# A change to a kernel

A Trainium2 kernel in Tile. Each change is traced through the code before it is run; then its result is given, and at the end why.

## The inputs

From the reference program:

~~~python
D_MODEL = 1024
BATCH = 1
SEQ = 256
DEPTH = 2
N_MIXERS = 3
BLOCK = 128
EPS = 1e-6
NEG = -1e30
SB_HEADS = 16
SB_HEAD_DIM = 64
DIL_GROUPS = ((128, 1), (512, 4), (2048, 16))
DIL_HEADS = 8
DIL_HEAD_DIM = 64
N_BUCKETS = 32
BUCKET_MAX_DIST = 2048
MLA_HEADS = 16
MLA_Q_RANK = 384
MLA_KV_RANK = 256
MLA_NOPE = 64
MLA_ROPE = 32
MLA_V = 64
ROPE_THETA = 10000.0
D_FF = 2816
CONV_W = 3
GRID_W = 64
CTX_LEN = 256
BRANCH_W = 512
NA_HEADS = 8
NA_DH = BRANCH_W // NA_HEADS
NA_WIN_R = 8
NA_WIN_C = 16
DA_HEADS = 4
DA_DH = 64
DA_VD = 2 * DA_DH
DA_QK = DA_HEADS * 2 * DA_DH
GM_GROUPS = 4
GM_CHUNK = 128
GM_GW = BRANCH_W // GM_GROUPS
N_BRANCH = 3
N_EXPERTS = 16
EC_CAPACITY = 2
EXPERT_FF = 1024
Q_BLOCK = 128
ROPE_AXIS = DA_DH // 2
N_MOD = 6
KV_SIZES = (BRANCH_W, BRANCH_W, DA_QK, DA_HEADS * DA_VD)
Q_SIZES = (BRANCH_W, DA_QK, BRANCH_W, BRANCH_W, N_BRANCH * D_MODEL)
KV_COLS = sum(KV_SIZES)
PROJ_COLS = KV_COLS + sum(Q_SIZES)
_drawn_inputs = setup_inputs
def setup_inputs(seed=0):
    out = dict(first_inputs(seed))
    for name, value in second_inputs(seed + 1).items():
        if name != "x":
            out[name + "_2"] = value
    return out
def setup_inputs(seed=0):
    import zlib
    import numpy as np
    out = dict(_drawn_inputs(seed))
    spreads = {}
    factors = {'b_ada_2': 4.487,
     'g_norm1_2': 6.529,
     'g_norm2_2': 8.0,
     'na_rpb_2': 8.0,
     'da_lam_q1_2': 8.0,
     'da_lam_k1_2': 8.0,
     'da_lam_q2_2': 8.0,
     'da_lam_k2_2': 8.0,
     'da_subln_g_2': 8.0,
     'gm_ln_g_2': 8.0,
     'gm_ln_b_2': 8.0,
     'gm_b_s_2': 7.076}
    for name, (base, spread) in spreads.items():
        noise = np.random.default_rng([zlib.crc32(name.encode()), seed]).standard_normal(out[name].shape)
        drawn = base * np.exp(spread * noise) if base else spread * noise
        out[name] = jnp.asarray(drawn.astype(out[name].dtype))
    for name, factor in factors.items():
        out[name] = (out[name] * factor).astype(out[name].dtype)
    return out
~~~

## The kernel

This version passes the check below. Parts that the changes do not touch are left out, as marked.

~~~python
import math
from contextlib import ExitStack
import numpy as np
import concourse.bass as bass
from concourse import mybir
from concourse._compat import with_exitstack
from concourse.masks import make_identity
F32 = mybir.dt.float32
F32R = mybir.dt.float32r
U32 = mybir.dt.uint32
AF = mybir.ActivationFunctionType
ALU = mybir.AluOpType
# ... lines 13 to 15 left out
D = 1024
# ... lines 17 to 59 left out
def model(ctx, tc, I, out):
    nc = tc.nc
    act, dve, pool_e, pe = nc.scalar, nc.vector, nc.gpsimd, nc.tensor
# ... lines 63 to 69 stand in the diff
        return psum.tile([128, 512], F32, name=name, tag="ps")
    def mm3(o, s, m, start, stop):
        pe.matmul(o, s[0], m[0], start=start, stop=False, skip_group_check=True)
        pe.matmul(o, s[0], m[1], start=False, stop=False, skip_group_check=True)
# ... lines 74 to 82 stand in the diff
        dims[-1] = [-step, n]
        return bass.AP(tensor=a.tensor, offset=a.offset + step * (n - 1), ap=dims)
    class Cat:
        def __init__(self, parts, n=4):
            self.parts, self.n = parts, n
        def __getitem__(self, ix):
            k = ix[1]
            if isinstance(k, slice):
                p, k = k.start // self.n, slice(k.start % self.n, (k.stop - 1) % self.n + 1)
            else:
                p, k = k // self.n, k % self.n
            return self.parts[p][(ix[0], k) + tuple(ix[2:])]
    class Flat:
        def __init__(self, parts, c):
            self.parts, self.c = parts, c
        def __getitem__(self, ix):
            _, k, cs = ix if len(ix) == 3 else (*ix, slice(0, self.c))
            a, b = k * self.c + cs.start, k * self.c + cs.stop
            return self.parts[a // 512][:, a % 512:(b - 1) % 512 + 1]
    class Ring:
        def __init__(self, stack, name, n, nh, order=None):
            if order is None:
                self.ps = [opool(stack, name, bufs=n, reuse_waits="tile")]
            else:
                ps = [opool(stack, f"{name}_{i}", reuse_waits="tile") for i in range(n)]
                self.ps = [ps[i] for i in order]
            self.at = 0
            self.h = opool(stack, name + "h", bufs=4 * nh, reuse_waits="tile") if nh else None
        def load(self, src, k, c):
            w = self.ps[self.at % len(self.ps)].tile([128, 2048], F32, name="w", tag="w8")
            self.at += 1
# ... lines 114 to 124 stand in the diff
            f = v.rearrange("p k c -> p (k c)")
            his, los = [], []
            for i in range(4):
                part = f[:, i * 512:i * 512 + 512]
                hi = p.tile([128, 512], F32R, name="wh", tag="wh")
                act.activation(hi, part, AF.Copy)
                lo = p.tile([128, 512], F32R, name="wl", tag="wl")
                dve.tensor_tensor(lo, part, hi.bitcast(F32), op=ALU.subtract)
                his.append(hi)
                los.append(lo)
# ... lines 135 to 140 stand in the diff
    sth = ExitStack()
    st1 = ExitStack()
    ring = Ring(sth, "rA", 3, 2)
    ring0 = ring.ps[0]
    ring.ps = [ring0, ring0, ring0, opool(st1, "rA3", reuse_waits="tile")]
    np_ = opool(st1, "np", reuse_waits="tile")
    st2 = ExitStack()
    ring.ps += [opool(st2, "rA4", reuse_waits="tile"), opool(st2, "rA5", reuse_waits="tile")]
# ... lines 149 to 151 left out
    ident = per.tile([128, 128], F32, name="ident")
# ... lines 153 to 155 left out
    cols = per.tile([128, 128], F32, name="cols")
    cw = [np_.tile([128, 176], F32, name=f"cw{l}") for l in range(2)]
    scT = per.tile([128, 8, 32], F32, name="scT")
    neglam = [per.tile([128, 1], F32, name=f"nl{l}") for l in range(2)]
    gsub = per.tile([128, 2], F32, name="gsub")
    modT = [per.tile([128, 3, 4, 4, 2], F32, name=f"modT{l}") for l in range(2)]
    gtr = [per.tile([128, 512], F32, name=f"gtr{l}") for l in range(2)]
    Amod = [[[per.tile([128, 8], F32, name=f"A{l}{s}{n}") for n in range(2)] for s in range(2)] for l in range(2)]
    rpbr = dram.tile([1, 7568], F32, name="rpbr")
    fdist = dram.tile([24, 384], F32, name="fdist")
# ... lines 166 to 181 stand in the diff
            pool_e.memset(scT, 0.0)
            act.activation(scT[:, :, 0:2], cols[:, 96:112].rearrange("p (r k) -> p k r", r=2), AF.Silu)
            for l in range(2):
                dve.tensor_scalar(gsub[:, l:l + 1], cols[:, 112 + l:113 + l], 1.0 - LAM_INIT[l], None, op0=ALU.mult)
# ... lines 186 to 237 left out
    def weave(*lists, then=None):
        at = [0] * len(lists)
# ... lines 240 to 242 left out
        for _ in range(sum(len(x) for x in lists)):
# ... lines 244 to 299 left out
    def hl_tile(p, tag, n, w, bufs=1):
# ... lines 301 to 304 left out
            return hl_tile(p[0], "hT", 4, S)
# ... lines 306 to 308 left out
        return tuple(Cat(x) for x in zip(hT_part(p, 0), hT_part(p, 1)))
    def norm_T(sp, x, xn, h, A=None, B=None, g=None, ny=None):
        run(norm_units(sp, x, xn, h, A, B, g, ny))
    def norm_units(sp, x, xn, h, A=None, B=None, g=None, ny=None, alone=False):
        def turned(t, c):
            def f():
                ts = slice(t * 128, t * 128 + 128)
# ... lines 316 to 341 left out
        dve.tensor_tensor(lo, src, hi.bitcast(F32), op=ALU.subtract)
    def u_projT(ring, src, h, evac):
        st = {}
# ... lines 345 to 376 left out
    def u_out(ring, src, kt, lhs, acc, last=2, fine=False):
# ... lines 378 to 382 left out
        def mk(ks, ts, ns=None):
# ... lines 384 to 401 left out
    def bcast_row(p, src, n, tag, bufs=1):
# ... lines 403 to 417 left out
        h = hl_tile(np_, "hT", 8, S)
        norm_T(np_, xr, xn, h, g=gb)
        return h, bcast_row(np_, I["norm_gains"][l, n + 1], D, "gb", 2)
    def u_mod(ring, l, g):
        st = {}
        def first():
            st["b"] = bank("b")
            mt = st["mt"] = per.tile([128, 512], F32, name="mt", tag="mt", bufs=1)
# ... lines 426 to 430 left out
        def part(k0):
            def f():
                if k0 == 0:
                    first()
                for k in range(k0, k0 + 2):
                    w = ring.load(I["w_ada_2"][l][k * 128:(k + 1) * 128, g * 2048:(g + 1) * 2048], 1, 2048)
                    for j in range(4):
                        pe.matmul(st["b"][32 * j:32 * j + 32], scT[:, k], w[:, 0, j * 512:j * 512 + 512], start=k == 0,
                                  stop=k == 7, skip_group_check=True)
            return f
        def fin():
            mt = st["mt"]
# ... lines 443 to 449 stand in the diff
            if g == 2:
                act.activation(gtr[l][64:128], mt[64:128], AF.Copy)
            for (gg, j0, n) in ((0, 2, 0), (2, 0, 1)):
# ... lines 453 to 476 left out
    def ev_copy(dst, scale=1.0):
# ... lines 478 to 481 left out
    def stick_breaking(l):
        with ExitStack() as st:
            h, gb = first_norm(l, 0)
            ap = opool(st, "sb", reuse_waits="tile")
# ... lines 486 to 502 left out
            def zz(p):
                def f():
# ... lines 505 to 509 left out
                    for j in range(2):
                        r = slice(64 * j, 64 * j + 64)
                        pe.matmul(bb[j][:, 256:384], kT[r, p, 128:256], qT[r, p, 128:256], start=True, stop=True,
                                  skip_group_check=True)
# ... lines 514 to 556 left out
            zp = opool(st, "sbz", reuse_waits="tile")
# ... lines 558 to 564 left out
            oT += hl_tile(np_, "hT", 8, S)
# ... lines 566 to 573 left out
    def softmax(sp, src, dst, ndim=2, scaled=True):
        nm = sp.tile([128, 1], F32, name="nm", tag="nm", bufs=6)
        dve.tensor_reduce(nm, src, axis=AX.XY if ndim == 3 else AX.X, op=ALU.max, negate=True)
        sm = sp.tile([128, 1], F32, name="sm", tag="sm", bufs=6)
        act.activation(dst, src, AF.Exp, bias=nm, accum_out=sm)
# ... lines 579 to 583 left out
    def dilated(l):
        with ExitStack() as st:
            h, gb = first_norm(l, 0)
            ap = opool(st, "dl", reuse_waits="tile")
# ... lines 588 to 591 left out
            def qk(pp):
                def tiles():
# ... lines 594 to 606 left out
            def ss(hd):
                pp, p2, j = hd // 4, hd // 2 % 2, hd % 2
                def f():
                    qT, kT, tb = QK[pp]
                    r = slice(64 * j, 64 * j + 64)
                    P = PP[hd] = [ap.tile([128, 3, 128], F32, name="P0", tag="P0", bufs=2),
                                  ap.tile([128, 3, 256], F32, name="P1", tag="P1", bufs=2)]
                    b0, b1, b2 = bank("b"), bank("b"), bank("b")
# ... lines 615 to 626 left out
            def tt(hd):
                def f():
                    P = PP[hd]
# ... lines 630 to 640 left out
            def av(p):
                def f():
                    b = bank("b")
                    for g in range(3):
                        for j in range(2):
# ... lines 646 to 649 left out
                            pe.matmul(o[:, 128:256], v[:, g, 1, hc], pt[:, g, 256:384], start=False, stop=g == 2,
                                      skip_group_check=True)
                    if p == 2:
                        oT.append(hl_tile(np_, "hT", 8, S))
# ... lines 654 to 678 left out
    def conv_ffn(l, mid=None):
        with ExitStack() as st:
            hv_ = opool(st, "hv", bufs=8, reuse_waits="tile")
            hd_ = opool(st, "hd", bufs=4, reuse_waits="tile")
            h, gb = first_norm(l, 2)
            ap = opool(st, "ff", reuse_waits="tile")
# ... lines 685 to 687 left out
            def up(ch):
# ... lines 689 to 692 left out
                for f2 in range(2):
# ... lines 694 to 696 left out
                    for i, w in enumerate((wg, wv)):
                        ps = b[:, i * 256:i * 256 + 256]
                        for k in range(8):
                            mm3(ps, sub(w, slice(None), k, slice(f2 * 128, f2 * 128 + 128)), sub(h, slice(None), k), k == 0, k == 7)
                    for i in range(2):
                        ps = b[:, i * 256:i * 256 + 256]
# ... lines 703 to 744 left out
    ring.ps, ring.at = [ring.ps[i % 6] for i in range(ring.at, ring.at + 6) if i % 6 < 4], 0
    late = opool(ctx, "late", side="right")
    xc = late.tile([128, 2, D], F32, name="xc", tag="w8")
    nc.sync.dma_start(xc, I["ctx_2"].rearrange("b (t p) d -> p (b t) d", p=128))
    iota_f = late.tile([128, 512], F32, name="iota_f")
# ... lines 750 to 757 stand in the diff
    pool_e.iota(tokid, pattern=[[128, 2]], base=0, channel_multiplier=1, allow_small_or_imprecise_dtypes=True)
    ones16 = late.tile([16, 128], F32R, name="ones16")
    dve.tensor_scalar(ones16, ident[:16, :], 0.0, 1.0, op0=ALU.mult, op1=ALU.add)
    sh, sh1 = ExitStack(), ExitStack()
    def hps():
        p = opool(sh1, "hp1", reuse_waits="tile", side="right")
        return opool(sh, "hp", reuse_waits="tile", side="right"), p
    hp = hps()
# ... lines 766 to 772 left out
    ring.ps = [ring0]
    X = (xr, xc)
    RT = {}
    def u_route(l, s, sp, half, pieces):
        st = {"r": {}, "h2": {}, "b": {}}
# ... lines 778 to 791 left out
        def sq(t, i):
            def f():
# ... lines 794 to 804 left out
                if i == n - 1:
                    pool_e.tensor_scalar(ss[t][:, 3:4], ss[t][:, i - 1:i], ss[t][:, i:i + 1], EPS, op0=ALU.add, op1=ALU.add)
                    st["r"][t] = rpow(late, ss[t][:, 3:4])
            return f
        def tr(t, i, on_act):
            def f():
                c = pieces[t][i]
# ... lines 812 to 820 stand in the diff
                    dve.tensor_copy(dst, b)
            return f
        def logits(t, i):
            def f():
# ... lines 825 to 831 stand in the diff
            def f():
                if t == 0:
                    st["aff"] = late.tile([128, 2, 16], F32, name="aff", tag="aff")
                aff = st["aff"][:, t]
                dve.scalar_tensor_tensor(aff, st["b"][t][:, 0:16], st["r"][t], BW, op0=ALU.mult, op1=ALU.add)
                mx = late.tile([128, 1], F32, name="mx", tag="mx", bufs=2)
                dve.tensor_reduce(mx, aff, axis=AX.X, op=ALU.max, negate=True)
                sm = late.tile([128, 1], F32, name="smx", tag="smx", bufs=2)
# ... lines 840 to 870 left out
        st = {}
# ... lines 872 to 881 left out
    def u_pieces(s, r, hp, tmp=None):
        xs = {}
        def at(t, n):
# ... lines 885 to 887 left out
        def hi(t, n):
            def f():
                x, h, _ = at(t, n)
# ... lines 891 to 906 left out
        if tmp is not None:
            return xs, [slow(*i) for i in tn]
        return xs, [hi(*i) for i in tn], [lo(*i) for i in tn]
    def u_gather(l, s, xs, engines):
        banks = {}
        def mm(c):
            def f():
# ... lines 914 to 920 stand in the diff
                to = xs["to"](c)
                bv = banks[c].rearrange("p (g e c) -> p g e c", e=to.shape[2], c=32)
                if engines[c % 2] is act:
                    act.activation(to, bv, AF.Identity, scale=Amod[l][s][1][:, c:c + 1], bias=shiftcol(l, s, 1, c))
                else:
                    dve.tensor_scalar(to, bv, Amod[l][s][1][:, c:c + 1], shiftcol(l, s, 1, c), op0=ALU.mult, op1=ALU.add)
            return f
        return [mm(c) for c in range(8)], [ev(c) for c in range(8)]
    def attn_streams(l, hp, tail, ring0=None):
        win = I["w_in_2"][l]
        with ExitStack() as st0:
            if l == 0:
                W8 = opool(st0, "qk", reuse_waits="tile").tile([128, 2, 4, S], F32R, name="qk")
# ... lines 934 to 942 left out
            ep = opool(st0, "ea", reuse_waits="tile")
            wsT = ep.tile([128, 512 + (64, 1088)[l]], F32, name="wsT")[:, :512]
            ring = ring0 or Ring(st0, f"rB{l}", 3, 2)
            sa = opool(st0, "sa", reuse_waits="tile")
            sb = opool(st0, "sb", reuse_waits="tile")
            ap = opool(st0, "at", reuse_waits="tile")
            NS = 5
            NP = 7
# ... lines 951 to 965 left out
            def g_rope(parts, h):
                out, last = [], None
                for k, col, scale in parts:
                    for i in range(2):
# ... lines 970 to 973 left out
                        def fin(st=st, k=k, i=i):
                            raw = st["raw"]
                            b2 = bank("b")
# ... lines 977 to 983 left out
                        last = fin
# ... lines 985 to 1033 left out
            def scores(b, slot, t, nk):
                w, ts = W8[:, slot], slice(t * 128, t * 128 + 128)
# ... lines 1036 to 1038 left out
            def na_units(isx, qT, ks, vs, y):
# ... lines 1040 to 1069 left out
                def tt(hd):
                    def f():
                        P = PP[hd]
# ... lines 1073 to 1103 left out
            def da_units(qT, ks, vs, y):
                nk = len(ks)
                w_ = 256 * nk
                PP, OB, AT = {}, {}, {}
# ... lines 1108 to 1110 left out
                def ss(u):
                    hd, t = divmod(u, 2)
                    def f():
                        P, R = [], []
# ... lines 1115 to 1128 left out
                def ta(u):
                    hd, t = divmod(u, 2)
                    def f():
# ... lines 1132 to 1136 left out
                        at = AT[u] = ap.tile([128, 512], F32, name="aT", tag="P", bufs=NP)
                        act.activation(at[:, :w_], b[:, :w_], AF.Copy)
                    return f
                def av(u):
                    hd, t = divmod(u, 2)
                    def f():
                        at = AT[u]
                        for kt in range(2 * nk):
                            pe.matmul(OB[t][:, hd * 128:hd * 128 + 128], at[:, kt * 128:kt * 128 + 128],
                                      vs[kt // 2][:, kt % 2, hd * 128:hd * 128 + 128], start=kt == 0, stop=kt == 2 * nk - 1,
                                      skip_group_check=True)
# ... lines 1148 to 1236 left out
            def stream(s, h, start, fill, nxt=None, before_out=None):
                between = []
                isx = s == 0
                if isx:
# ... lines 1241 to 1243 left out
                    ks, vs = [kvc[0], kx], [kvc[1], vx]
                else:
                    g1 = g_k(kvc[0], KA, h) + g_v(kvc[1], VA, h)
                    ks, vs = [kvc[0]], [kvc[1]]
# ... lines 1248 to 1265 left out
                yb = []
# ... lines 1267 to 1348 left out
            if l == 0:
# ... lines 1350 to 1352 left out
                xs = {}
                def ctx_pieces():
# ... lines 1355 to 1357 left out
                    xs["G"] = gp.tile([128, 2, 512], F32R, name="G", tag="G")
# ... lines 1359 to 1367 left out
            else:
                W8 = late.tile([128, 2, 4, S], F32R, name="qk", tag="w8")
# ... lines 1370 to 1373 left out
                return stream(0, hx, [], u_mod(ring, 1, 2)), None
    def moe(l, ss, hp, sh, r, tail, ctx=None):
        ns = len(ss)
# ... lines 1377 to 1391 stand in the diff
            rg = mo.tile([128, 32], F32, name="rg")
            def rowsel(sel, p0):
                sv = sel.rearrange("p (r s c) -> p r s c", r=rep, s=ns)
                for s in range(ns):
                    dve.tensor_copy(sv[:, :, s], ident[:, p0 + s:p0 + s + 1, None].to_broadcast([128, rep, 32]))
            rst = ExitStack()
            rp = opool(rst, "rt", reuse_waits="tile", side="right")
            sel16 = rp.tile([16, 2 * ns, rep, ns, 32], F32, name="sel16")
            pool_e.memset(sel16, 0.0)
            def sel(s):
                si = ss.index(s)
                val, ixf = RT[s]
                dve.tensor_scalar(sel16[:, si, :, si], ixf[:, None, :].to_broadcast([16, rep, 32]), float(256 * si), None,
# ... lines 1405 to 1433 stand in the diff
            hb0 = [bank("h") for _ in range(4 if ns == 2 else 1)]
            if ns == 2:
                ctx["to"] = lambda c: xin[:, :, c, :, 1]
                gc, ec = ctx["gather"]
                run([u for c in range(2, 6) for u in (ec[c - 2], gc[c])])
            run(px[:2])
            if ns == 2:
                run([ec[4], gc[6], ec[5], gc[7], ec[6], ec[7]])
            xs["G"] = (ctx["gp"] if ctx else rp).tile([128, 2, 512], F32R, name="G", tag="G")
            oh = u_onehot(0, lambda: per.tile([128, 512], F32R, name="bd", tag="mt", bufs=1), xs["G"])
            run([oh[0], pl[0], oh[1], pl[1], oh[2]])
# ... lines 1445 to 1459 stand in the diff
            for i in range(2):
                for si in range(ns):
                    pe.matmul(brg[:, 16 * i:16 * i + 16], sel16[:, i * ns + si].rearrange("p r s c -> p (r s c)"),
                              ident[:16, :16], start=si == 0, stop=si == ns - 1, skip_group_check=True)
            if ns == 2:
                for q in range(2):
                    r_ = slice(64 * q, 64 * q + 64)
                    dve.tensor_copy(rg[r_, 0:16].rearrange("p (i g) -> p i g", i=2),
# ... lines 1468 to 1472 left out
            ap = opool(st, "ex", reuse_waits="tile")
            gt = ap.tile([128, D], F32, name="gt")
            def pairs(hb):
                Se, yb, last = {}, {}, {}
                def gated(hb):
                    hd = ap.tile([128, 1024], F32, name="hd", tag="hd")
                    for n in range(2):
                        c = slice(n * 512, n * 512 + 512)
                        act.activation(hd[:, c], hb[n], AF.Silu)
                        dve.tensor_tensor(hd[:, c], hb[2 + n], hd[:, c], op=ALU.mult)
                    return hd
                def turned(p, hd):
                    for n in range(2):
# ... lines 1486 to 1520 stand in the diff
                        dve.tensor_scalar(Se[p], iota_f, rg[:, p:p + 1], None, op0=ALU.is_equal)
                    if i % 2 == 0:
                        yb["g"] = per.tile([128, 512], F32, name="yg", tag="mt", bufs=1)
                    yg = yb["g"]
                    xs_ = slice(i * 256, i * 256 + 256)
                    yh = ap.tile([128, 256], F32R, name="yh", tag="yh", bufs=2)
                    yl = ap.tile([128, 256], F32R, name="yl", tag="yl", bufs=2)
                    dve.scalar_tensor_tensor(yg[:, c_], last[i] if p == 7 else yb[p][n][:, c_], rg[:, 8 + p:9 + p], gt[:, xs_], op0=ALU.mult, op1=ALU.mult)
                    evac_hl(yh, yl, yg[:, c_])
                    for s in reversed(ss):
                        for t in range(2):
# ... lines 1532 to 1534 left out
                            pe.matmul(b[:, :256], lhs, yl, start=False, stop=True)
                            x = X[s][:, t, xs_]
                            dve.tensor_tensor(x, x, b[:, :256], op=ALU.add)
                hd = gated(hb)
# ... lines 1539 to 1545 stand in the diff
                            added(p - 2, i)
                    hd = gated(hb)
                    second(p - 1)
                turned(6, hd)
                added(5, 0)
                added(5, 1)
                added(5, 2)
                added(5, 3)
# ... lines 1554 to 1569 stand in the diff
                for n in range(ns):
                    ns_ = slice(n * 512, n * 512 + 512)
                    act.activation(hd[64:128, ns_], hb[n][0:64], AF.Silu)
                    dve.tensor_tensor(hd[64:128, ns_], hb[n][64:128], hd[64:128, ns_], op=ALU.mult)
                return hd
            def second_product(e, hd):
                w2 = I["w_e2_2"][l, e]
                Se = ap.tile([128, 256 * ns], F32R, name="Se", tag="Se", bufs=1)
                dve.tensor_scalar(Se, iota_f[:, :256 * ns], rg[:, e:e + 1], None, op0=ALU.is_equal)
# ... lines 1579 to 1617 stand in the diff
                        c_ = slice(c, c + 256)
# ... lines 1619 to 1625 stand in the diff
                            for t in range(2):
                                b = bank("b")
                                lhs = Se[:, s * 256 + t * 128:s * 256 + t * 128 + 128]
                                pe.matmul(b[:, :256], lhs, yh, start=True, stop=False)
                                pe.matmul(b[:, :256], lhs, yl, start=False, stop=True)
                                x = X[s][:, t, xs_]
                                dve.tensor_tensor(x, x, b[:, :256], op=ALU.add)
            gate_rows(ap, gt, l, 1, rowsel, (lambda: per.tile([128, 512], F32, name="sel", tag="mt", bufs=1)) if ns == 2 else None)
            if ns == 2:
                return pairs(hb0)
            hd = gated(0, hb0)
# ... lines 1637 to 1646 stand in the diff
    tail = ExitStack()
    r, ctx_g = attn_streams(0, hp, tail, ring)
    sth.close()
    moe(0, [0, 1], hp, sh, r, tail, ctx_g)
    sh1.close()
    hp = hps()
    r, _ = attn_streams(1, hp, tail)
# ... lines 1654 to 1668 left out
def kernel(**inputs):
# ... lines 1670 to 1673 left out
    arrays, I = {}, {}
# ... lines 1675 to 1678 left out
    for key, a in arrays.items():
        I[key[3:-5]] = nc.dram_tensor(key, a.shape, mybir.dt.from_np(a.dtype), kind="ExternalInput").ap()
# ... lines 1681 to 1685 left out
~~~

## The check

Each version is built for the chip and then run in the instruction-level simulator with its race detector on. The run must end, and the outputs must be finite and agree with the reference within bounds. A version can fail by a data race, a semaphore race, a deadlock, NaN or inf, wrong values, a read of memory that it has not written, or a refusal by the build. The simulator fills memory that was never written with NaN and refuses most reads of bytes that still belong to an earlier tile. Tile gives a tile its slot at its first write; tiles of one tag take their slots in the order in which the code first writes them, while other ready work may be reordered; a deadlock over slots is found when the kernel is built.

## Change 1, to the kernel above

~~~diff
--- before.py
+++ after.py
@@ -63,7 +63,7 @@
     def opool(stack, name, bufs=1, **kw):
         return stack.enter_context(tc.tile_pool(name=name, bufs=bufs, **kw))
     per = opool(ctx, "per")
-    early = [opool(ctx, f"early{i}", reuse_waits="tile") for i in range(2)]
+    early = opool(ctx, "early", reuse_waits="tile")
     psum = opool(ctx, "psum", bufs=8, space=PSUM)
     dram = opool(ctx, "dram", space=DRAM)
     def bank(name):
@@ -74,9 +74,9 @@
         pe.matmul(o, s[1], m[0], start=False, stop=stop, skip_group_check=True)
     def sub(hl, *ix):
         return hl[0][ix], hl[1][ix]
-    def pair(k, start=0):
-        o = k // 2 * 256 + k % 2 - start
-        return slice(o, o + 255, 2)
+    def quad(k):
+        o = k // 4 * 512 + k % 4
+        return slice(o, o + 509, 4)
     def backwards(a):
         dims = [list(d) for d in a.ap]
         step, n = dims[-1]
@@ -114,11 +114,6 @@
             v = w[:, :k * c].rearrange("p (k c) -> p k c", c=c)
             nc.sync.dma_start(v, src.rearrange("(k p) c -> p k c", p=128))
             return v
-        def load_pairs(self, src):
-            w = self.ps[self.at % len(self.ps)].tile([128, 2048], F32, name="w", tag="w8")
-            self.at += 1
-            nc.sync.dma_start(w, src.rearrange("(p k) c -> p (k c)", k=2))
-            return w.rearrange("p (k c) -> p k c", k=2)
         def split(self, v, p=None):
             p = p or self.h
             c = v.shape[2]
@@ -135,6 +130,57 @@
             return Flat(his, c), Flat(los, c)
         def hl(self, src, k, c, p=None):
             return self.split(self.load(src, k, c), p)
+    class Blocks:
+        def __init__(self, places, first):
+            self.places = [("whole", p) if len(p) == 1 else ("halves", p) for p in places]
+            self.first, self.at, self.tiles = first, 0, {}
+        def halves(self, i):
+            kind, p = self.places[i]
+            if i not in self.tiles:
+                if kind == "whole":
+                    t = p[0].tile([128, 4096], F32, name="w", tag="w16")
+                    self.tiles[i] = [t[:, 0:2048], t[:, 2048:4096], t]
+                else:
+                    self.tiles[i] = [q.tile([128, 2048], F32, name="w", tag="w8") for q in p]
+            return self.tiles[i]
+        def start(self, srcs):
+            assert len(srcs) == self.first and self.at == 0
+            out = [self.halves(i)[:2] for i in range(self.first)]
+            self.at = self.first
+            for j in range(2):
+                for d, src in zip(out, srcs):
+                    nc.sync.dma_start(d[j].rearrange("p (k c) -> p k c", k=2),
+                                      src.rearrange("(p k) c -> p k c", k=4)[:, 2 * j:2 * j + 2])
+            return [self.block(d) for d in out]
+        def block(self, d):
+            return Cat([x.rearrange("p (k c) -> p k c", c=1024) for x in d], 2 if len(d) == 2 else 4)
+        def take(self):
+            n, at, f = len(self.places), self.at, self.first
+            self.at += 1
+            if n <= at < n + f:
+                free = [self.halves(i)[j] for j in range(2) for i in range(f)]
+                return free[2 * (at - n):2 * (at - n) + 2]
+            h = self.halves(at % n)
+            return h[2:] if len(h) == 3 else h
+        def load(self, src):
+            d = self.take()
+            v = src.rearrange("(p k) c -> p k c", k=4)
+            if len(d) == 1:
+                nc.sync.dma_start(d[0], src.rearrange("(p k) c -> p (k c)", k=4))
+            else:
+                for j in range(2):
+                    nc.sync.dma_start(d[j].rearrange("p (k c) -> p k c", k=2), v[:, 2 * j:2 * j + 2])
+            return self.block(d)
+        def load_columns(self, srcs):
+            out, d = [], []
+            for src in srcs:
+                if not d:
+                    t = self.take()
+                    d = [x[:, i:i + 1024] for x in t for i in range(0, x.shape[1], 1024)]
+                w = d.pop(0).rearrange("p (k c) -> p k c", k=4)
+                nc.sync.dma_start(w, src.rearrange("(p k) c -> p k c", k=4))
+                out.append(w)
+            return out
     xr = per.tile([128, 2, D], F32, name="xr")
     for t in range(2):
         nc.sync.dma_start(xr[:, t], I["x"][0, t * 128:t * 128 + 128])
@@ -166,16 +212,16 @@
     b = bank("b")
     nc.sync.dma_start(rows[64:80], I["g_norm1_2"].rearrange("l (c p) -> (l c) p", p=128))
     nc.sync.dma_start(rows[80:96], I["g_norm2_2"].rearrange("l (c p) -> (l c) p", p=128))
-    rows2 = per.tile([128, 512], F32, name="rows2", tag="mt", bufs=1)[0:8, 0:256]
-    nc.sync.dma_start(rows2, I["g_norm2_2"].rearrange("l (i q) -> (l i) q", q=256))
+    rows2 = per.tile([128, 512], F32, name="rows2", tag="mt", bufs=1)[0:4]
+    nc.sync.dma_start(rows2, I["g_norm2_2"].rearrange("l (i q) -> (l i) q", q=512))
     nc.sync.dma_start(rows[96:104], I["c_2"].rearrange("b (c p) -> (b c) p", p=128))
     nc.sync.dma_start(rows[104:112], I["c_ctx_2"].rearrange("(c p) -> c p", p=128))
     nc.sync.dma_start(rows[112:114], I["da_subln_g_2"])
     pe.transpose(b[:, :128], rows, ident)
-    for k in range(2):
-        pe.transpose(b[:, 128 + 8 * k:136 + 8 * k], rows2[:, pair(k)], ident[:8, :8])
+    for k in range(4):
+        pe.transpose(b[:, 128 + 4 * k:132 + 4 * k], rows2[:, quad(k)], ident[:4, :4])
     dve.tensor_copy(cols, b[:, :128])
-    dve.tensor_copy(cols[:, 80:96].rearrange("p (i k) -> p k i", k=2), b[:, 128:144].rearrange("p (k i) -> p k i", k=2))
+    dve.tensor_copy(cols[:, 80:96].rearrange("p (i k) -> p k i", k=4), b[:, 128:144].rearrange("p (k i) -> p k i", k=4))
     def prologue():
         with ExitStack() as st:
             tp = opool(st, "pro", side="right")
@@ -443,7 +489,7 @@
             dve.tensor_tensor(mt, mt, st["b"], op=ALU.add)
             b2 = bank("b")
             for q in range(4):
-                pe.transpose(b2[:, q * 128:q * 128 + 128], mt[:, pair(q) if g else slice(q * 128, q * 128 + 128)], ident)
+                pe.transpose(b2[:, q * 128:q * 128 + 128], mt[:, quad(q) if g else slice(q * 128, q * 128 + 128)], ident)
             dve.tensor_copy(modT[l][:, g], b2.rearrange("p (b j r) -> p b j r", b=4, j=4)[:, :, :, 0:2])
             if g == 1:
                 act.activation(gtr[l][0:64], mt[0:64], AF.Copy)
@@ -750,8 +796,8 @@
     pool_e.iota(iota_f, pattern=[[1, 512]], base=0, channel_multiplier=0, allow_small_or_imprecise_dtypes=True)
     WR = [late.tile([128, 8, 16], F32, name=f"wr{l}") for l in range(2)]
     for l in range(2):
-        nc.sync.dma_start(WR[l].rearrange("p (i k) e -> p i k e", k=2),
-                          I["w_router_2"][l].rearrange("(i p k) e -> p i k e", p=128, k=2))
+        nc.sync.dma_start(WR[l].rearrange("p (i k) e -> p i k e", k=4),
+                          I["w_router_2"][l].rearrange("(i p k) e -> p i k e", p=128, k=4))
     WRA = late.tile([128, 8, 16], F32, name="wra")
     BW = late.tile([128, 16], F32, name="bw")
     tokid = late.tile([128, 2], F32, name="tokid")
@@ -812,9 +858,15 @@
                 b = bank("b")
                 if c.start % 512 == 0:
                     st["h2"][t, c.start // 512] = half()
-                for k in range(c.start // 128, c.stop // 128):
-                    pe.transpose(b[:, k * 128 - c.start:k * 128 - c.start + 128], X[s][:, t, pair(k)], ident)
-                dst, b = st["h2"][t, c.start // 512][:, c.start % 512:(c.stop - 1) % 512 + 1], b[:, :c.stop - c.start]
+                n = (c.stop - c.start) // 4
+                r = slice(c.start % 512 // 4, c.start % 512 // 4 + n)
+                for k in range(4):
+                    o, x = b[r, k * 128:k * 128 + 128], X[s][:, t, c.start + k:c.stop - 3 + k:4]
+                    if r.start:
+                        pe.matmul(o, x, ident, start=True, stop=True, skip_group_check=True)
+                    else:
+                        pe.transpose(o, x, ident)
+                dst, b = st["h2"][t, c.start // 512][r], b[r]
                 if on_act:
                     act.activation(dst, b, AF.Copy)
                 else:
@@ -825,7 +877,7 @@
                 if i == 0:
                     st["b"][t] = bank("b")
                 c = pieces[t][i]
-                for k in range(c.start // 128, c.stop // 128):
+                for k in range(c.start // 512 * 4, c.stop // 512 * 4):
                     pe.matmul(st["b"][t][:, 0:16], st["h2"][t, k // 4][:, k % 4 * 128:k % 4 * 128 + 128], WRA[:, k], start=k == 0, stop=k == 7)
             return f
         def soft(t):
@@ -914,7 +966,7 @@
                 b = banks[c] = bank("b")
                 for t in range(2):
                     for i in range(2):
-                        pe.matmul(b, xs[c // 4][i][:, t, pair(c % 4)], xs["G"][:, t], start=t == 0 and i == 0, stop=t == 1 and i == 1)
+                        pe.matmul(b, xs[c // 4][i][:, t, quad(c % 4)], xs["G"][:, t], start=t == 0 and i == 0, stop=t == 1 and i == 1)
             return f
         def ev(c):
             def f():
@@ -1377,15 +1429,13 @@
         rep = 4 // ns
         M = 32 * ns
         with ExitStack() as st:
+            nb = 7 if ns == 2 else 8
+            ps = [opool(st, f"rE{l}_{i}", reuse_waits="tile") for i in range(nb + ns - 1)]
             if ns == 2:
-                ring = Ring(st, f"rE{l}", 15, 0, [8, 9, 10, 11, 12, 13, 14, 0, 3, 1, 2, 4, 5, 6, 7])
-                ring.ps.append(hp[1])
-                ring.ps[0:0] = early
+                places = [[early]] + [[ps[i]] for i in (4, 5, 6, 0, 1, 2, 3)] + [[ps[7], hp[1]]]
             else:
-                ring = Ring(st, f"rE{l}", 17, 0, [0, 1, 2, 3, 4, 12, 13, 6, 5, 7, 8, 10, 9, 11, 14, 15, 16])
-                ring.ps[0:0] = [late]
-                ring.ps[6:6] = [hp[1]]
-                ring.ps[0:0] = early
+                places = [[early], [ps[0]], [ps[1]], [late, hp[1]]] + [[ps[i]] for i in (6, 2, 3, 4, 5, 7)]
+            blocks = Blocks(places, 4 if ns == 2 else 2)
             mo = opool(st, "mo", reuse_waits="tile")
             G = ns
             xin = mo.tile([128, 16 // G, 8, G, ns, 32], F32, name="xin")
@@ -1405,29 +1455,46 @@
                                   op0=ALU.add)
                 dve.tensor_copy(sel16[:, ns + si, :, si], val[:, None, :].to_broadcast([16, rep, 32]))
             def ld(w, i):
-                return ring.load_pairs(w[i * 256:i * 256 + 256])
-            def first_products(hb, p, i):
-                es = (2 * p, 2 * p + 1)
-                ts = [[ld(I[n][l, e], i) for e in es] for n in ("w_e1_2", "w_e3_2")]
-                for j in range(2):
-                    for kk in range(2):
-                        k = 2 * i + kk
-                        for n in range(2):
-                            for q in range(2):
-                                pe.matmul(hb[2 * j + n][64 * q:64 * q + 64], xin[:, p, k, q].rearrange("p s c -> p (s c)"),
-                                          ts[j][q][:, kk, n * 512:n * 512 + 512], start=k == 0, stop=k == 7, skip_group_check=True)
-            def first_product(hb, e, i):
-                if ns == 2:
-                    return first_products(hb, e, i)
-                t1, t3 = ld(I["w_e1_2"][l, e], i), ld(I["w_e3_2"][l, e], i)
-                for kk in range(2):
-                    k = 2 * i + kk
+                return blocks.load(w[i * 512:i * 512 + 512])
+            F = {}
+            def first_products(hb, p, i, j, ks=range(4)):
+                if (p, i) not in F:
+                    F[p, i] = {}
+                if j not in F[p, i]:
+                    F[p, i][j] = [ld(I["w_e3_2" if j else "w_e1_2"][l, 2 * p + q], i) for q in range(2)]
+                for kk in ks:
+                    k = 4 * i + kk
+                    for n in range(2):
+                        for q in range(2):
+                            pe.matmul(hb[2 * j + n][64 * q:64 * q + 64], xin[:, p, k, q].rearrange("p s c -> p (s c)"),
+                                      F[p, i][j][q][:, kk, n * 512:n * 512 + 512], start=k == 0, stop=k == 7,
+                                      skip_group_check=True)
+            def first_product(hb, e, i, ks=range(4)):
+                if (e, i) not in F:
+                    F[e, i] = [ld(I[n][l, e], i) for n in ("w_e1_2", "w_e3_2")]
+                t1, t3 = F[e, i]
+                for kk in ks:
+                    k = 4 * i + kk
                     lhs = xin[:, e, k, 0, 0]
                     fl = dict(start=k == 0, stop=k == 7, skip_group_check=True)
                     for n in range(2):
                         ns_ = slice(n * 512, n * 512 + 512)
                         pe.matmul(hb[0][32 * n:32 * n + 32], lhs, t1[:, kk, ns_], **fl)
                         pe.matmul(hb[0][64 + 32 * n:96 + 32 * n], lhs, t3[:, kk, ns_], **fl)
+            def opening(hb, u):
+                i, ks = u // 2, range(u % 2 * 2, u % 2 * 2 + 2)
+                if ns == 1:
+                    if u == 0:
+                        F[0, 0] = blocks.start([I[n][l, 0, 0:512] for n in ("w_e1_2", "w_e3_2")])
+                    return first_product(hb, 0, i, ks)
+                if u == 0:
+                    w = blocks.start([I[n][l, q, 0:512] for n in ("w_e1_2", "w_e3_2") for q in range(2)])
+                    F[0, 0] = {0: w[0:2], 1: w[2:4]}
+                if u < 2:
+                    for j in range(2):
+                        first_products(hb, 0, 0, j, ks)
+                else:
+                    first_products(hb, 0, 1, u - 2)
             xs, px, pl = u_pieces(0, r, hp)
             xs["to"] = lambda c: xin[:, :, c, :, 0]
             gx, ex = u_gather(l, 0, xs, (dve, act))
@@ -1445,15 +1512,15 @@
             if ns == 2:
                 sel(1)
             run([gx[0], gx[1], ex[0], ex[1]])
-            first_product(hb0, 0, 0)
+            opening(hb0, 0)
             run([gx[2], gx[3], ex[2], ex[3]])
             run(px[2:])
             run(pl[2:])
-            first_product(hb0, 0, 1)
+            opening(hb0, 1)
             run([gx[4], gx[5], ex[4], ex[5]])
-            first_product(hb0, 0, 2)
             run([gx[6], gx[7], ex[6], ex[7]])
-            first_product(hb0, 0, 3)
+            opening(hb0, 2)
+            opening(hb0, 3)
             sel(0)
             tail.close()
             brg = bank("rg")
@@ -1486,35 +1553,39 @@
                         b = bank("b")
                         for c in range(4):
                             k = 4 * n + c
-                            pe.transpose(b[:, c * 128:c * 128 + 128], hd[:, pair(k) if p < 7 else slice(k * 128, k * 128 + 128)], ident)
+                            pe.transpose(b[:, c * 128:c * 128 + 128], hd[:, quad(k)], ident)
                         act.activation(xin[:, p, 4 * n:4 * n + 4].rearrange("p k q s c -> p k (q s c)"),
                                        b.rearrange("p (k m) -> p k m", k=4), AF.Copy)
-                def quarter(n):
-                    if n == 0:
+                def rows_of(p, k, q):
+                    return xin[:, p, k].rearrange("p q s c -> p (q s c)")[:, 64 * q:64 * q + 64]
+                def last_products(ns_, ks):
+                    if not last:
                         Se[7] = ap.tile([128, 512], F32R, name="Se", tag="Se", bufs=1)
-                    b = bank("y")
-                    w = [ring.load(I["w_e2_2"][l, 14 + q][:, n * 256:n * 256 + 256], 8, 256) for q in range(2)]
-                    for k in range(8):
-                        for q in range(2):
-                            pe.matmul(b[64 * q:64 * q + 64, 0:256],
-                                      xin[:, 7, k].rearrange("p q s c -> p (q s c)")[:, 64 * q:64 * q + 64], w[q][:, k],
-                                      start=k == 0, stop=k == 7, skip_group_check=True)
-                    last[n] = b[:, 0:256]
+                        w2 = [I["w_e2_2"][l, 14 + q] for q in range(2)]
+                        last["w"] = [ld(w, 0) for w in w2]
+                        last["c"] = blocks.load_columns([w[512:1024, n * 256:n * 256 + 256] for n in range(4) for w in w2])
+                    for n in ns_:
+                        if ks[0] == 0:
+                            last[n] = bank("y")[:, 0:256]
+                        for k in ks:
+                            for q in range(2):
+                                w = last["w"][q][:, k, n * 256:n * 256 + 256] if k < 4 else last["c"][2 * n + q][:, k - 4]
+                                pe.matmul(last[n][64 * q:64 * q + 64], rows_of(7, k, q), w, start=k == 0, stop=k == 7,
+                                          skip_group_check=True)
                 def second(p):
                     Se[p] = ap.tile([128, 512], F32R, name="Se", tag="Se", bufs=1)
                     yb[p] = [bank("y") for _ in range(2)]
                     def product(q, w, k, cols):
                         pe.matmul(yb[p][cols.start // 512][64 * q:64 * q + 64, cols.start % 512:(cols.stop - 1) % 512 + 1],
-                                  xin[:, p, k, :].rearrange("p q s c -> p (q s c)")[:, 64 * q:64 * q + 64], w,
-                                  start=k == 0, stop=k == 7, skip_group_check=True)
+                                  rows_of(p, k, q), w, start=k == 0, stop=k == 7, skip_group_check=True)
                     w2 = [I["w_e2_2"][l, 2 * p + q] for q in range(2)]
-                    for i in range(4):
+                    for i in range(2):
                         w = [ld(w2[q], i) for q in range(2)]
-                        for kk in range(2):
+                        for kk in range(4):
                             for n in range(2):
                                 cols = slice(n * 512, n * 512 + 512)
                                 for q in range(2):
-                                    product(q, w[q][:, kk, cols], 2 * i + kk, cols)
+                                    product(q, w[q][:, kk, cols], 4 * i + kk, cols)
                 def added(p, i):
                     n, c_ = i // 2, slice(i % 2 * 256, i % 2 * 256 + 256)
                     if i == 0:
@@ -1539,7 +1610,7 @@
                 for p in range(1, 7):
                     hb = [bank("h") for _ in range(4)]
                     for i in range(4):
-                        first_products(hb, p, i)
+                        first_products(hb, p, i // 2, i % 2)
                         if i == 0:
                             turned(p - 1, hd)
                         if p > 1:
@@ -1554,16 +1625,17 @@
                 second(6)
                 hb = [bank("h") for _ in range(4)]
                 for i in range(4):
-                    first_products(hb, 7, i)
+                    first_products(hb, 7, i // 2, i % 2)
                     added(6, i)
                 turned(7, gated(hb))
-                quarter(0)
-                quarter(1)
+                last_products(range(4), range(4))
+                last_products([0], range(4, 8))
+                last_products([1], range(4, 8))
                 added(7, 0)
-                quarter(2)
+                last_products([2], range(4, 8))
                 added(7, 1)
+                last_products([3], range(4, 8))
                 added(7, 2)
-                quarter(3)
                 added(7, 3)
             def gated(e, hb):
                 hd = ap.tile([128, 512 * ns], F32, name="hd", tag="hd")
@@ -1579,39 +1651,36 @@
                 b = bank("b")
                 hT = ap.tile([128, 8, M], F32, name="hT", tag="hT", bufs=1)
                 for c in range(4 * ns):
-                    pe.transpose(b[:, c * 64:c * 64 + 64], hd[64:128, pair(c) if e < 15 else slice(c * 128, c * 128 + 128)],
+                    pe.transpose(b[:, c * 64:c * 64 + 64], hd[64:128, quad(c)],
                              ident[64:128, 64:128])
                 if ns == 2:
                     act.activation(hT.rearrange("p k m -> p (k m)"), b, AF.Copy)
                 else:
                     act.activation(hT.rearrange("p (n c) m -> p c n m", n=2), b[:, 0:256].rearrange("p (c n m) -> p c n m", n=2, m=32),
                                    AF.Copy)
-                yb = [bank("y") for _ in range(2)]
-                def product(q, w, k, cols, kk, last):
-                    pe.matmul(yb[cols.start // 512][M * q:M * q + M, cols.start % 512:(cols.stop - 1) % 512 + 1], hT[:, k], w,
-                              start=kk == 0, stop=last, skip_group_check=True)
                 ng = 128 // M
                 per_g = 8 // ng
+                w = [ld(w2, 0)]
+                def product(to, k, w):
+                    q, kk = divmod(k, per_g)
+                    pe.matmul(to[M * q:M * q + M], hT[:, k], w, start=kk == 0, stop=kk == per_g - 1, skip_group_check=True)
                 if e < 15:
-                    w2t = {}
-                    for j in range(per_g // 2):
-                        for q in range(ng):
-                            i = q * per_g // 2 + j
-                            w2t[i] = ld(w2, i)
+                    yb = [bank("y") for _ in range(2)]
+                    y = [yb[i // 2][:, i % 2 * 256:i % 2 * 256 + 256] for i in range(4)]
+                    w.append(ld(w2, 1))
                     for kk in range(per_g):
                         for n in range(2):
-                            cols = slice(n * 512, n * 512 + 512)
                             for q in range(ng):
                                 k = q * per_g + kk
-                                product(q, w2t[k // 2][:, k % 2, cols], k, cols, kk, kk == per_g - 1)
+                                product(yb[n], k, w[k // 4][:, k % 4, n * 512:n * 512 + 512])
                 else:
-                    for n in range(4):
-                        cols = slice(n * 256, n * 256 + 256)
-                        w = ring.load(w2[:, cols], 8, 256)
-                        for kk in range(per_g):
-                            for q in range(ng):
-                                k = q * per_g + kk
-                                product(q, w[:, k], k, cols, kk, kk == per_g - 1)
+                    y = [bank("y")[:, 0:256] for _ in range(4)]
+                    wc = blocks.load_columns([w2[512:1024, n * 256:n * 256 + 256] for n in range(4)])
+                    for i in range(2):
+                        for n in range(4):
+                            for kk in range(per_g):
+                                for k in (2 * i * per_g + kk, (2 * i + 1) * per_g + kk):
+                                    product(y[n], k, wc[n][:, k - 4] if i else w[0][:, k, n * 256:n * 256 + 256])
                 for n in range(2):
                     yg = per.tile([128, 512], F32, name="yg", tag="mt", bufs=1)
                     for c in range(0, 512, 256):
@@ -1619,7 +1688,7 @@
                         xs_ = slice(n * 512 + c, n * 512 + c + 256)
                         yh = ap.tile([128, 256], F32R, name="yh", tag="yh", bufs=2)
                         yl = ap.tile([128, 256], F32R, name="yl", tag="yl", bufs=2)
-                        dve.scalar_tensor_tensor(yg[:, c_], yb[n][:, c_], rg[:, 16 + e:17 + e], gt[:, xs_], op0=ALU.mult,
+                        dve.scalar_tensor_tensor(yg[:, c_], y[2 * n + c // 256], rg[:, 16 + e:17 + e], gt[:, xs_], op0=ALU.mult,
                                                  op1=ALU.mult)
                         evac_hl(yh, yl, yg[:, c_])
                         for s in reversed(ss):
@@ -1637,10 +1706,8 @@
             for e in range(1, 16):
                 hb = [bank("h") for _ in range(ns)]
                 first_product(hb, e, 0)
+                second_product(e - 1, hd)
                 first_product(hb, e, 1)
-                second_product(e - 1, hd)
-                first_product(hb, e, 2)
-                first_product(hb, e, 3)
                 hd = gated(e, hb)
             second_product(15, hd)
     gp = opool(sh, "gp", reuse_waits="tile", side="right")
~~~

### Trace

1. The hunks in order.
 - `early`: two pools become one pool; its tag becomes `w16` (16 KiB).
 - `pair` is replaced by `quad`, stride 4 in groups of 512. `load_pairs` goes.
 - `Blocks` is new: places, `halves`, `start`, `take`, `load`, `load_columns`.
 - `rows2` becomes [4, 512]; four transposes feed `cols[:, 80:96]`.
 - `u_mod` uses `quad` for g of 1 and 2; the `WR` DMA uses k=4.
 - `tr` writes partition ranges of bank `b` and of `h2`; `logits` runs per 512 columns.
 - `u_gather` uses `quad`.
 - `moe`: pools `rE`, `places`, `opening`, `first_products`, `last_products`, `second`, `second_product` and the e loop.

2. Bounds and layout of `quad`. `quad(3)` is slice(3, 512, 4), which is 128 elements ending at 511. `quad(7)` is slice(515, 1024, 4). The feature of chunk k on partition p is 512*(k//4) + 4p + k%4. `WR` by "(i p k) e" with k=4 gives i*512 + 4p + k, which is the same.
 `cols`: `rows2` row l*2+i, transposed by `quad(k)`, lands in column 128+4k+(l*2+i) and is copied to 80+8l+4i+k, chunk 4i+k of layer l. The last column written is 143, inside b[:, 128:144].
 `u_mod`: `mt` row block j holds columns j*512..., so `modT` at (b=q, j) is j*512+4p+q. All three vectors agree. Group 0 stays plain, as norm 1 needs, and the gates come from `mt` rows directly.

3. `tr`. For a piece 256:512, n=64 and r=64:128. x is X[:, t, 256+k : 509+k : 4], whose indices are 256+k to 508+k, 64 of them. The output is b[64:128, k*128:+128]. As a matmul, x.T @ ident gives [64, 128], which fits. For 0:256 the range starts at partition 0 and `transpose` is used. Each start=True clears bits, not data, over its own quadrants (the Trainium skill's PSUM page), and the four k write disjoint columns, so nothing is lost. `dst` is `h2[...][r]` with 512 columns, equal in shape to `b[r]`.
 Is a start partition illegal? `pieces` is left out; any multiple of 128 columns gives multiples of 32 partitions, and the old loop over c.start//128 already required multiples of 128. A range such as 32:96 cannot be excluded from the printed lines, so a small doubt stays.

4. `logits`. Piece 0:256 gives range(0, 0), 256:512 gives range(0, 4), 768:1024 gives range(4, 8). Does anything read an unwritten part of `h2`? The matmuls wait until the piece that ends the half, and `tr` creates the half at c.start % 512 == 0, so every piece precedes it. The last read of each half stays in the same unit as before, so the `h2` slot need does not grow.

5. `u_gather`. `quad(c % 4)` now spans all 512 columns of a half, where chunks 0 and 1 used to need columns 0 to 255. For x, `run(px[:2])` precedes gx[0]. The old gx[2] and gx[3] needed columns 256 to 511 and already ran before `px[2:]`, so px[:2] covers the first half for both t. `pl[0]`, `pl[1]` stand in the same way. The context gathers gc[0] and gc[1] are in lines left out; the units are indexed (t, n), as in `at(t, n)`, which suggests whole halves.

6. `Blocks` with ns=2. nb=7 gives 8 pools: seven of 16 KiB plus ps[7] at 8 KiB, 122880 bytes, equal to the old 15 x 8192. `early` is 16384 before and after. With ns=1 the total is 8 x 16384 = 131072 against 17 x 8192 = 139264, so space shrinks.
 Places are 9, first=4. `start` writes half 0 of tiles 0 to 3, then half 1, and sets at=4. Source order is e1q0, e1q1, e3q0, e3q1, matching F[0,0] = {0: w[0:2], 1: w[2:4]}. `Cat(..., 2)` maps kk=3 to part 1, row 1; rows are 4p+kk.
 Takes 4 to 7 serve `opening` 2 and 3; take 8 is [ps[7], hp[1]]. Take 9 returns half 0 of tiles 0 and 1, take 10 half 0 of 2 and 3, takes 11 and 12 the second halves. Take 13 is place 4, take 18 is place 0 whole.

7. Is a block overwritten before its last read in program order? `first_products` takes two and uses them at once; `second` likewise. `last_products` holds 2 blocks plus 8 columns of 1024, which is 2 takes: four of nine places. Tile 0's halves are last read in `opening(hb0, 1)`, before take 9. Each tile is allocated once per `Blocks`, so later DMAs are tracked overwrites of the same tile. No live block is lost.

8. ns=1. Ten places, first=2. `opening(2)` takes 2 and 3, the latter [late, hp[1]]. Takes 10 and 11 give t0h0/t1h0 and t0h1/t1h1. at is 4 after the opening, 94 after fifteen experts; e=15 uses 94 and 95, and 95 % 10 = 5 is a whole pool, giving four columns. `late`'s `w8` holds the layer-1 `W8`, last read in attention before `moe(1)`. hp[1] is now written earlier than before, at `opening(hb0, 2)`, yet that stands after the attention, the last reader of `hT_part(hp, 1)`. A hidden later use of `w8` in hp[1] could deadlock against the persistent tile; no printed line has one.

9. `xin` readiness. `opening(0)` reads chunks 0, 1 after ex[1]; `opening(1)` chunks 2, 3 after ex[3]; `opening(2)` for ns=2 reads 4 to 7 after ex[7]. The context's ec[7] runs before all of them. Good.

10. PSUM count. In `pairs`: hb 4, yb 2, plus at most two transient, within 8. Each hb[2*j+n] gets k 0 to 7 in order, start on k==0 and stop on k==7, with q on partitions 0-63 and 64-127, hence separate quadrants. `last` opens four y banks after `gated` has read hb, and `added(6, 3)` has finished yb[6]; `added(7, i)` follows the finishing call for index i each time. `if not last` is true only once.

11. Second products. `turned` uses `quad(k)` for all p and `second` uses rows 512i+4p+kk; both agree. In `last_products`, k<4 comes from the block and k≥4 from columns 2n+q, row k-4, feature 512+4p+k-4. For ns=1, M=32 and per_g=2: e<15 uses w[k//4][:, k%4]; at e=15, i=0 gives k 0 to 3 and i=1 gives 4 to 7, each pair opened by kk=0 and stopped by kk=1 on its own quadrant. `y[2n + c//256]` matches the column quarter. `hT` index 4n+c comes from hd[..., quad(c)], feature 512n+4p+c, correct.

12. Weighing. No fault found. The riskiest access is the reuse of half tiles in takes 9 to 12; the line `free = [self.halves(i)[j] for j in range(2) for i in range(f)]` returns halves whose readers were all issued in `opening` 0 and 1. Remaining doubt lies in left-out lines: `pieces`, the context gathers, other `w8` users of hp[1]. The forecast is a pass.

Verdict before the run: it passes the check (chance of passing: 84 in 100).

### Result

The version passed the check. It also gave the right result on a Trainium2 chip.

## Why change 1 passed

A near version read memory that it had not written, or went out of bounds:

~~~text
RuntimeError: Attempt to read data for sbuf tensor xin_14976 (id: 2528) accessed memory that's potentially conflicting with
  - s4_14184 (line 1004, id: 2402)
~~~

From that version to this one:

~~~diff
--- before.py
+++ after.py
@@ -1519,6 +1519,6 @@
             opening(hb0, 1)
             run([gx[4], gx[5], ex[4], ex[5]])
+            run([gx[6], gx[7], ex[6], ex[7]])
             opening(hb0, 2)
-            run([gx[6], gx[7], ex[6], ex[7]])
             opening(hb0, 3)
             sel(0)
~~~

The easiest place to break is the opening for `ns == 2`. `opening(hb0, 2)` calls `first_products(hb, 0, 1, u - 2)` with the default `ks=range(4)`, so it reads `xin` chunks 4 to 7 (`k = 4 * i + kk`). The slot `xin[:, :, c, :, 0]` of chunks 6 and 7 is first written by `ex[6]` and `ex[7]`. The line `run([gx[6], gx[7], ex[6], ex[7]])` stands before `opening(hb0, 2)`, and that keeps the read legal; the context slot is filled earlier, through `ec[7]`.

The near version has that `run` after `opening(hb0, 2)`. The reads then come before their writer in program order, and the bytes still belong to an earlier tile: the message names `xin_14976` and `s4_14184`. The message does not name the reading instruction; likely it is the `ns == 2` matmul on chunk 6 or 7. For `ns == 1` the same call has `ks` 0 and 1, so chunks 4 and 5, which `ex[4]` and `ex[5]` had written.

The rule, that the bytes of a tile may in most cases be read only after their write is issued, comes from the check's text and the message.

The trace in hindsight. The forecast was right. Step 9 decided it: "`opening(2)` for ns=2 reads 4 to 7 after ex[7]" is exactly the order that the near version breaks. The recounted figures hold: 9 places, 122880 bytes, and `at` 4 after the `ns == 1` opening and 94 after fifteen trips of six takes. Steps 3 and 4 rested on left-out `pieces`, step 5 on "which suggests whole halves", step 8 on unseen users of `hp[1]`. The pass settles those doubts for the simulator and, by the reported right result, for that chip run. Step 12 ranked half-tile reuse highest; no printed run tests that line alone.

To carry over. When a loop over weights is regrouped so that one call reads more chunks of an activation tile, list for each branch the chunk indices it reads and check that the evacuation writing the last of them is issued before the call.
